# A change to a kernel

A Trainium2 kernel in Tile. Each change is traced through the code before it is run; then its result is given, and at the end why.

## The inputs

From the reference program:

~~~python
D_MODEL = 2048
BATCH = 1
SEQ = 512
DEPTH = 1
DEC_BATCH = 1
DEC_SEQ = 64
PAST_LEN = 512
CHUNK = 64
N_META = 16
MIX_WIDTH = D_MODEL
POOL_WIDTH = MIX_WIDTH // 2
POOL_WINDOWS = (2, 4, 8, 16)
POOL_GROUPS = len(POOL_WINDOWS)
POOL_GROUP_DIM = POOL_WIDTH // POOL_GROUPS
POOL_STATE = max(POOL_WINDOWS) - 1
ATTN_WIDTH = MIX_WIDTH - POOL_WIDTH
DIFF_HEADS = 8
V_DIM = ATTN_WIDTH // DIFF_HEADS
HALF_DIM = V_DIM // 2
QK_DIM = 2 * HALF_DIM
QK_WIDTH = DIFF_HEADS * QK_DIM
IN_WIDTH = POOL_WIDTH + 2 * QK_WIDTH + ATTN_WIDTH
ATT_SCALE = HALF_DIM ** -0.5
D_FF = -(-8 * D_MODEL // (3 * 256)) * 256
NUM_BUCKETS = 32
MAX_DISTANCE = 128
QB = 128
EPS = 1e-6
SUBLN_EPS = 1e-5
NEG_INF = -1e30
kernel_name = "hymba_pool_diffattn_stream_step"
_drawn_inputs = setup_inputs
def setup_inputs(seed: int = 0) -> dict:
    key = jax.random.key(seed)
    ks = jax.random.split(key, 24)
    f32 = jnp.float32
    nrm = lambda k, s, sc: jax.random.normal(k, s, f32) * sc
    gain = lambda k, s: 1.0 + 0.1 * jax.random.normal(k, s, f32)
    return {
        "x_prompt": nrm(ks[0], (BATCH, SEQ, D_MODEL), 1.0),
        "x_sample": nrm(ks[1], (DEC_BATCH, DEC_SEQ, D_MODEL), 1.0),
        "cache_k": nrm(ks[2], (DEPTH, DEC_BATCH, N_META + PAST_LEN, DIFF_HEADS, QK_DIM), 1.0),
        "cache_v": nrm(ks[3], (DEPTH, DEC_BATCH, N_META + PAST_LEN, DIFF_HEADS, V_DIM), 1.0),
        "state_pool": nrm(ks[4], (DEPTH, DEC_BATCH, POOL_STATE, POOL_WIDTH), 1.0),
        "meta": nrm(ks[5], (N_META, D_MODEL), 1.0),
        "g_mix": gain(ks[6], (DEPTH, D_MODEL)),
        "w_in": nrm(ks[7], (DEPTH, D_MODEL, IN_WIDTH), D_MODEL ** -0.5),
        "w_pool": nrm(ks[8], (DEPTH, POOL_GROUPS, POOL_GROUP_DIM, POOL_GROUP_DIM), POOL_GROUP_DIM ** -0.5),
        "pool_scale": gain(ks[9], (DEPTH, POOL_WIDTH)),
        "lambda_q1": nrm(ks[10], (DEPTH, HALF_DIM), 0.1),
        "lambda_k1": nrm(ks[11], (DEPTH, HALF_DIM), 0.1),
        "lambda_q2": nrm(ks[12], (DEPTH, HALF_DIM), 0.1),
        "lambda_k2": nrm(ks[13], (DEPTH, HALF_DIM), 0.1),
        "g_subln": gain(ks[14], (DEPTH, V_DIM)),
        "w_out": nrm(ks[15], (DEPTH, MIX_WIDTH, D_MODEL), MIX_WIDTH ** -0.5),
        "g_ffn": gain(ks[16], (DEPTH, D_MODEL)),
        "w_gate": nrm(ks[17], (DEPTH, D_MODEL, D_FF), D_MODEL ** -0.5),
        "w_up": nrm(ks[18], (DEPTH, D_MODEL, D_FF), D_MODEL ** -0.5),
        "w_down": nrm(ks[19], (DEPTH, D_FF, D_MODEL), D_FF ** -0.5),
        "rel_bias": nrm(ks[20], (NUM_BUCKETS, DIFF_HEADS), 0.5),
        "g_final": gain(ks[21], (D_MODEL,)),
    }
def setup_inputs(seed=0):
    import zlib
    import numpy as np
    out = dict(_drawn_inputs(seed))
    spreads = {}
    factors = {}
    for name, (base, spread) in spreads.items():
        noise = np.random.default_rng([zlib.crc32(name.encode()), seed]).standard_normal(out[name].shape)
        drawn = base * np.exp(spread * noise) if base else spread * noise
        out[name] = __import__('jax').numpy.asarray(drawn.astype(out[name].dtype))
    for name, factor in factors.items():
        out[name] = (out[name] * factor).astype(out[name].dtype)
    return out
~~~

## The kernel

This version passes the check below. Parts that the changes do not touch are left out, as marked.

~~~python
import math
from contextlib import ExitStack
import numpy as np
import concourse.bass as bass
import concourse.tile as tile
from concourse import mybir
from concourse.masks import make_identity
from concourse._compat import with_exitstack
F32 = mybir.dt.float32
F32R = mybir.dt.float32r
AF = mybir.ActivationFunctionType
ALU = mybir.AluOpType
AX = mybir.AxisListType
PSUM = bass.MemoryType.PSUM
DRAM = bass.MemoryType.DRAM
P = 128
D = 2048
KT = D // P
SEQ = 512
NM = 16
NS = 64
NP = NM + SEQ
NT = NP + NS
NQ = SEQ + NS
HEADS = 8
POOLW = 1024
STATE = 15
WINDOWS = (2, 4, 8, 16)
DFF = 5632
FT = DFF // P
EPS = 1e-6
SUBLN_EPS = 1e-5
LAMBDA_INIT = 0.8 - 0.6 * math.exp(0.0)
ATT_SCALE = 0.125
NEG = -1e30
RELW = 783
BIASW = 656
LOG_SHIFT = 2.0 ** -44
# ... lines 39 to 45 stand in the diff
def hymba_step(
    ctx: ExitStack, tc: tile.TileContext,
    x_prompt, x_sample, cache_k, cache_v, state_pool, meta, g_mix, w_in, w_pool,
    pool_scale, lq1, lk1, lq2, lk2, g_subln, w_out, g_ffn, w_gate, w_up, w_down,
    rel_bias, g_final, onehot,
    y_prompt, y_sample, k_prompt, v_prompt, pool_prompt, k_sample, v_sample, pool_sample,
):
    nc = tc.nc
    x_prompt, x_sample = x_prompt[0], x_sample[0]
    cache_k, cache_v = cache_k[0, 0], cache_v[0, 0]
    state_pool = state_pool[0, 0]
    y_prompt, y_sample = y_prompt[0], y_sample[0]
    k_prompt, v_prompt = k_prompt[0, 0], v_prompt[0, 0]
    k_sample, v_sample = k_sample[0, 0], v_sample[0, 0]
    pool_prompt, pool_sample = pool_prompt[0, 0], pool_sample[0, 0]
    def cols(v):
# ... lines 62 to 69 stand in the diff
    make_identity(nc, ident)
    ones_d = const.tile([P, P], F32, name="ones_d")
    nc.vector.memset(ones_d, 1.0 / D)
    ones_v = const.tile([P, P], F32, name="ones_v")
    nc.vector.memset(ones_v, 1.0 / P)
    ones1 = const.tile([P, P], F32, name="ones1")
    nc.vector.memset(ones1, 1.0)
    cst = const.tile([P, 4], F32, name="cst")
    nc.vector.memset(cst[:, 0:1], EPS * LOG_SHIFT)
    nc.vector.memset(cst[:, 1:2], SUBLN_EPS * LOG_SHIFT)
    nc.vector.memset(cst[:, 2:3], EXP_SHIFT)
    neglam = const.tile([P, 1], F32, name="neglam")
    def rsqrt_m2(y, ms, eps, eps_col, a, b):
        nc.scalar.activation(a, ms, AF.Ln, scale=LOG_SHIFT, bias=cst[:a.shape[0], eps_col:eps_col + 1])
        nc.scalar.activation(y, a, AF.Exp, scale=-0.5, bias=cst[:a.shape[0], 2:3])
        nc.vector.tensor_tensor(a, y, y, op=ALU.mult)
        nc.vector.scalar_tensor_tensor(b, ms, eps, a, op0=ALU.add, op1=ALU.mult)
        nc.vector.scalar_tensor_tensor(y, b, -3.0, y, op0=ALU.add, op1=ALU.mult)
    def split(hl, src, n):
        a = nc.scalar.activation(hl[:, 0, :n], src, AF.Copy)
        b = nc.vector.tensor_tensor(hl[:, 1, :n], src, hl.bitcast(F32)[:, 0, :n], op=ALU.subtract)
        return a, b
    def mm3(ps, w, x, first, last):
        nc.tensor.matmul(ps, lhsT=w(0), rhs=x(0), start=first, stop=False)
        nc.tensor.matmul(ps, lhsT=w(0), rhs=x(1), start=False, stop=False)
        nc.tensor.matmul(ps, lhsT=w(1), rhs=x(0), start=False, stop=last)
    def load_raw(src, k0, c0, nk=RK):
        raw = wts.tile([P, nk, P], F32, name="wraw", bufs=3)
        nc.sync.dma_start(out=raw, in_=src.rearrange("(k p) n -> p k n", p=P)[:, k0:k0 + nk, c0:c0 + P])
        return raw
    def load_w(src, k0, c0, nk=RK, gain=None, pool=None, tags=None, raw=None):
        raw = load_raw(src, k0, c0, nk) if raw is None else raw
        parts = []
        for i, kk in enumerate(range(0, nk, WK)):
            if pool is None:
                ws = wts.tile([P, 2, WK, P], F32R, name="ws", bufs=4)
            else:
                ws = pool.tile([P, 2, WK, P], F32R, name="ws", tag=tags)
            r, f = raw[:, kk:kk + WK], ws.bitcast(F32)
            if gain is None:
                nc.scalar.activation(ws[:, 0], r, AF.Copy)
                nc.vector.tensor_tensor(ws[:, 1], r, f[:, 0], op=ALU.subtract)
            else:
                for k in range(WK):
                    g = gain[:, k0 + kk + k:k0 + kk + k + 1]
                    nc.scalar.activation(ws[:, 0, k, :], r[:, k, :], AF.Copy, scale=g)
                    nc.vector.scalar_tensor_tensor(ws[:, 1, k, :], r[:, k, :], g, f[:, 0, k, :],
                                                   op0=ALU.mult, op1=ALU.subtract)
            parts.append(ws)
        return lambda i, k: parts[k // WK][:, i, k % WK, :]
    late = ctx.enter_context(ExitStack())
    ub0 = late.enter_context(tc.tile_pool(name="ub0", bufs=1))
    ubuf = [ub0.tile([P, NP + STATE + NS], F32, name=f"u{m}") for m in range(2)]
    S0 = NP + STATE
    mixb_stack = ExitStack()
    mixb = mixb_stack.enter_context(tc.tile_pool(name="mixb", bufs=1)).tile([P, HEADS, NQ], F32, name="mixb")
    w_next = {}
    def w_chunk(col, k0, raw=None):
        if (col, k0) not in w_next:
# ... lines 129 to 135 stand in the diff
    with tc.tile_pool(name="xraw", bufs=1, side="right") as xp, \
            tc.tile_pool(name="xps", bufs=2, space=PSUM) as xps:
        xr = xp.tile([P, 5, D], F32, name="xr")
        xg = x_prompt[P - NM:SEQ - NM].rearrange("(t p) c -> p t c", p=P)
        for c0, c1 in ((0, 256), (256, 512), (512, 1024), (1024, 1536), (1536, D)):
            cs = slice(c0, c1)
            nc.gpsimd.dma_start(out=xr[0:NM, 0, cs], in_=meta[:, cs])
            nc.sync.dma_start(out=xr[NM:P, 0, cs], in_=x_prompt[0:P - NM, cs])
            nc.sync.dma_start(out=xr[:, 1:4, cs], in_=xg[:, :, cs])
            nc.gpsimd.dma_start(out=xr[0:NM, 4, cs], in_=x_prompt[SEQ - NM:SEQ, cs])
            nc.sync.dma_start(out=xr[NM:80, 4, cs], in_=x_sample[:, cs])
            if c0 == W0AT:
                raw0 = load_raw(w_in[0], 0, POOLW + 1024)
        vrows = const.tile([42, P], F32, name="vrows")
        for r, v in ((0, g_mix[0]), (KT, g_ffn[0]), (2 * KT, pool_scale[0])):
            nc.scalar.dma_start(out=vrows[r:r + v.shape[0] // P], in_=v.rearrange("(k p) -> k p", p=P))
        nc.scalar.dma_start(out=vrows[40:42], in_=g_subln[0].partition_broadcast(2))
        vcols = const.tile([P, 42], F32, name="vcols")
        ps = pj.tile([P, 512], F32, name="pj")
        nc.tensor.transpose(out=ps[:, 0:42], in_=vrows, identity=ident[:42, :42])
        nc.vector.tensor_copy(vcols, ps[:, 0:42])
        gffn, psc, gsub0 = vcols[:, KT:2 * KT], vcols[:, 2 * KT:40], vcols[:, 40:41]
        gsub = const.tile([P, 1], F32, name="gsub")
        nc.vector.tensor_scalar(gsub, gsub0, -0.5 * (1.0 - LAMBDA_INIT), None, op0=ALU.mult)
        oh = xp.tile([32, RELW], F32, name="oh")
        tb = xp.tile([32, HEADS], F32, name="tb")
        t8 = xp.tile([HEADS, RELW], F32, name="t8")
# ... lines 163 to 165 left out
        for k in range(KT):
            if k in (0, 4):
                w_chunk(POOLW + 1024, 2 * k, raw0 if k == 0 else None)
            ps = xps.tile([P, NT], F32, name="xT")
            for t in range(5):
                rows = P if t < 4 else 80
                nc.tensor.transpose(out=ps[:, P * t:P * t + rows], in_=xr[:rows, t, k * P:k * P + P],
                                    identity=ident[:rows, :rows])
            xs[k] = act.tile([P, 2, NT], F32R, name=f"x{k}", tag="act")
            behind = split(xs[k], ps, NT)
            if k >= 5 and squares:
                t, c = squares.pop(0)
                rows = P if t < 4 else 80
                sq = xp.tile([P, 1024], F32, name="xsq", bufs=2)
                xc, acc = xr[:rows, t, c * 1024:c * 1024 + 1024], ssq[:rows, t, c:c + 1]
                if t < 3:
                    nc.scalar.activation(sq[:rows], xc, AF.Square, accum_out=acc)
                else:
                    nc.vector.tensor_tensor_reduce(sq[:rows], xc, xc, 1.0, 0.0, ALU.mult, ALU.add, acc)
        ms = st[:, 0, :]
        nc.vector.tensor_reduce(ms, ssq, axis=AX.X, op=ALU.add)
        nc.vector.tensor_scalar(ms, ms, 1.0 / D, None, op0=ALU.mult)
        rsqrt_m2(st[:, 1, :], ms, EPS, 0, st[:, 2, :], st[:, 3, :])
        nc.vector.tensor_scalar(ms, st[:, 1, :], -0.5, None, op0=ALU.mult)
        ps = xps.tile([P, NT], F32, name="xT")
        for t in range(5):
            rows = P if t < 4 else 80
            dg = xp.tile([P, P], F32, name="dg", bufs=2)
            nc.vector.tensor_scalar(dg, ident, st[:, 0, t:t + 1], None, op0=ALU.mult)
            nc.tensor.matmul(ps[:, P * t:P * t + rows], lhsT=ones1[:rows, :], rhs=dg[:rows, :rows], start=True, stop=True)
        nc.vector.tensor_copy(rstd_bc, ps)
        lv = xp.tile([P, 4, 64], F32, name="lv")
        for i, v in enumerate((lq1, lk1, lq2, lk2)):
            nc.gpsimd.dma_start(out=lv[:, i, :], in_=v[0].partition_broadcast(P))
        with tc.issue_after(behind[0].ins), tc.issue_after(behind[1].ins):
            lsum = xp.tile([P, 2], F32, name="lsum")
            lpr = xp.tile([P, 2, 64], F32, name="lpr")
            nc.vector.tensor_tensor(lpr[:, 0, :], lv[:, 0, :], lv[:, 1, :], op=ALU.mult)
# ... lines 204 to 208 left out
        for c0, c1 in ((0, 392), (392, RELW)):
            ps = pj.tile([P, 512], F32, name="pj")
# ... lines 211 to 216 left out
    slots = {}
# ... lines 218 to 224 left out
    def project(col, lo, after):
        n = (NT - lo) // 2
        ps = [pj.tile([P, 512], F32, name="pj") for _ in range(2)]
        for k0 in range(0, KT, RK):
# ... lines 229 to 233 left out
            for k in range(RK):
                kk = k0 + k
                for c in range(2):
                    c0 = lo + c * n
# ... lines 238 to 242 left out
    atn = atn_stack.enter_context(tc.tile_pool(name="atn", bufs=1, side="right"))
# ... lines 244 to 259 left out
    def split_k(dst, src, c0, n):
        cs, f = slice(c0, c0 + n), dst.bitcast(F32)
# ... lines 262 to 265 left out
    class Head:
        def __init__(self, h):
            self.h = h
            self.e, self.parts, self.o = {}, {}, {}
        def scaled(self, which, lo, after, scale=None):
            tmp = atn.tile([P, NT], F32, name="tmp", bufs=2)
# ... lines 272 to 287 left out
        def proj_q(self, after):
# ... lines 289 to 292 left out
            tmp = self.scaled(0, NM, after, ATT_SCALE)
            self.q = q = atn.tile([P, 3, NQ], F32R, name="q")
            for m in range(2):
                r, src = slice(64 * m, 64 * m + 64), tmp[64 * m:64 * m + 64, NM:NT]
# ... lines 297 to 339 left out
        def scores(self, j, m, ci):
            kt, rows = (self.kp, P) if j < 4 else (self.ks, NS)
            nk = 144 + P * j if j < 4 else NT
# ... lines 343 to 351 left out
            c0, c1 = ci * (nk // nch), (ci + 1) * (nk // nch)
# ... lines 353 to 400 left out
        def values(self, j0):
            n = 256 if j0 < 4 else NS
            ops = pso.tile([P, 512], F32, name="O")
            parts = self.parts[j0]
            o = mixb[:, self.h, P * j0:P * j0 + n]
            sq = atn.tile([P, 256], F32, name="sq", bufs=2)[:, :n]
            if j0 < 4:
                for pi, (t, rows, c, w) in enumerate(parts):
                    mm3(ops[:, c:n], lambda i: self.vp[:rows, i, t, :], lambda i: w[:rows, i, :], pi == 0, pi == len(parts) - 1)
                nc.scalar.activation(o, ops[:, :n], AF.Copy)
            else:
                for pi, (t, rows, c, w) in enumerate(parts):
                    nc.tensor.matmul(ops[:, 0:2 * n].rearrange("p (i q) -> p i q", i=2), lhsT=self.vs[:rows, 0, t, :],
                                     rhs=w[:rows], start=pi == 0, stop=False)
                    nc.tensor.matmul(ops[:, 0:n], lhsT=self.vs[:rows, 1, t, :], rhs=w[:rows, 0, :],
                                     start=False, stop=pi == len(parts) - 1)
                nc.scalar.activation(sq, ops[:, n:2 * n], AF.Copy)
                nc.vector.tensor_tensor(o, ops[:, 0:n], sq, op=ALU.add)
            nc.vector.tensor_tensor(sq, o, o, op=ALU.mult)
            self.o[j0] = o, sq, n
        def norm(self, j0):
            o, sq, n = self.o[j0]
            ps = ptile()[:, :n]
            nc.tensor.matmul(ps, lhsT=ones_v, rhs=sq, start=True, stop=True)
            y = atn.tile([P, 256], F32, name="ny")[:, :n]
            b = atn.tile([P, 256], F32, name="nb")[:, :n]
            rsqrt_m2(y, ps, SUBLN_EPS, 1, sq, b)
            nc.vector.scalar_tensor_tensor(o, o, gsub, y, op0=ALU.mult, op1=ALU.mult)
    def put_head(hd):
        s = clock[0]
        unit = s + 5
        for j in range(4):
            for m in range(2):
                for ci in range(1 if j < 3 else 2):
                    at(unit, lambda j=j, m=m, ci=ci: hd.scores(j, m, ci))
                    unit += 1
        at(s + 15, lambda: hd.wt_tiles(0, 0))
        at(s + 16, lambda: hd.wt_last(0))
        at(s + 21, hd.v_rows)
        at(s + 23, lambda: hd.wt_tiles(2, 0))
        at(s + 24, lambda: hd.wt_tiles(2, 2))
        at(s + 25, lambda: hd.wt_last(2))
        for u in range(4):
            at(s + 26 + u, lambda u=u: hd.scores(4, u // 2, u % 2))
        at(s + 27, hd.v_cache)
        at(s + 28, lambda: hd.values(0))
        at(s + 31, lambda: hd.values(2))
        at(s + 33, lambda: hd.norm(0))
        at(s + 35, lambda: hd.norm(2))
        at(s + 39, hd.wt_sample)
        at(s + 43, lambda: hd.values(4))
        at(s + 47, lambda: hd.norm(4))
    def w_col(which, h):
        return POOLW + 1024 * which + h * P
    for h in range(HEADS):
        hd = Head(h)
        hd.proj_k(w_col(0, h))
        at(clock[0] + 6, hd.k_rows)
        at(clock[0] + 10, hd.k_cache)
        hd.proj_q(w_col(2, h))
        put_head(hd)
        hd.proj_v(w_col(1, h + 1) if h < HEADS - 1 else 0)
    def proj_u(m):
        u = ubuf[m]
        for ps, c0, c1 in project(m * P, 0, (m + 1) * P if m < HEADS - 1 else None):
            ce = min(c1, NP)
            nc.vector.tensor_tensor(u[:, c0:ce], ps[:, :ce - c0], rstd_bc[:, c0:ce], op=ALU.mult)
            if c1 > NP:
                nc.vector.tensor_tensor(u[:, S0:S0 + NS], ps[:, NP - c0:NT - c0], rstd_bc[:, NP:NT], op=ALU.mult)
    for m in range(2):
        proj_u(m)
# ... lines 472 to 479 stand in the diff
    def mm_tile():
        return pz.tile([P, 512], F32, name="mm", tag="mm")
    mixs = [None] * KT
    def split_head(h):
        pool, n, tag = (mxb, NQ, f"mx{h}") if h < MXB else (act, NT, "act")
        mixs[HEADS + h] = pool.tile([P, 2, n], F32R, name=f"mx{h}", tag=tag)
        split(mixs[HEADS + h], mixb[:, h, :], NQ)
# ... lines 487 to 493 stand in the diff
        split_head(h)
    mixb_stack.close()
    def out_proj(m, k0):
        ps = [mm_tile() for _ in range(2)]
        w = load_w(w_out[0], k0, m * P)
        for k in range(HEADS):
            for c in range(2):
                mm3(ps[c][:, :288], lambda i: w(i, k), lambda i: mixs[k0 + k][:, i, c * 288:c * 288 + 288],
# ... lines 502 to 508 stand in the diff
    nc.vector.memset(stt, 0.0)
    nc.gpsimd.dma_start(out=stt[0:STATE], in_=state_pool)
    L = S0 + NS
    pooled = {}
    def pool_state(m):
        u = ubuf[m]
        ps = mm_tile()
        nc.tensor.transpose(out=ps[:, 0:NM], in_=stt[:, m * P:m * P + P], identity=ident[:NM, :NM])
        nc.vector.tensor_copy(u[:, NP:S0], ps[:, 0:STATE])
        ps = mm_tile()
        for j, c0 in enumerate((NP - NM, L - NM)):
            nc.tensor.transpose(out=ps[:NM, j * P:j * P + P], in_=u[:, c0:c0 + NM], identity=ident)
        pgs = plp.tile([NM, 2, P], F32, name="pgs")
        nc.scalar.activation(pgs, ps[:NM, 0:2 * P].rearrange("p (j e) -> p j e", e=P), AF.Copy)
        nc.gpsimd.dma_start(out=pool_prompt[:, m * P:m * P + P], in_=pgs[1:NM, 0, :])
        nc.gpsimd.dma_start(out=pool_sample[:, m * P:m * P + P], in_=pgs[1:NM, 1, :])
    def pool_means(m):
        u, win = ubuf[m], WINDOWS[m // 2]
        a = plp.tile([P, L], F32, name="pa")
        nc.gpsimd.tensor_tensor(a[:, 1:L], u[:, 1:L], u[:, 0:L - 1], op=ALU.add)
        sh = 2
        while sh < win:
            b = plp.tile([P, L], F32, name="pa")
            nc.gpsimd.tensor_tensor(b[:, 2 * sh - 1:L], a[:, 2 * sh - 1:L], a[:, sh - 1:L - sh], op=ALU.add)
            a, sh = b, 2 * sh
        p = plp.tile([P, NQ], F32, name="pp", bufs=1)
        for d0, c0, n in ((0, NM, SEQ), (SEQ, S0, NS)):
            nc.vector.scalar_tensor_tensor(p[:, d0:d0 + n], a[:, c0:c0 + n], 1.0 / win, u[:, c0:c0 + n],
                                           op0=ALU.mult, op1=ALU.subtract)
        pooled[m] = plp.tile([P, 2, NQ], F32R, name="phl")
        split(pooled[m], p, NQ)
    def pool_map(g):
        wp = plp.tile([P, 2, 256], F32, name="wpr", bufs=1)
        nc.gpsimd.dma_start(out=wp, in_=w_pool[0, g].rearrange("(k p) n -> p k n", p=P))
        wps = plp.tile([P, 2, 2, 256], F32R, name="wps", bufs=1)
        nc.scalar.activation(wps[:, 0], wp, AF.Copy)
        nc.vector.tensor_tensor(wps[:, 1], wp, wps.bitcast(F32)[:, 0], op=ALU.subtract)
        for dt in range(2):
            m = 2 * g + dt
            mixs[m] = act.tile([P, 2, NT], F32R, name=f"ma{m}", tag="act")
            for c in range(2):
                cs = slice(c * 288, c * 288 + 288)
                ps = mm_tile()[:, :288]
                for k in range(2):
                    mm3(ps, lambda i: wps[:, i, k, dt * P:dt * P + P], lambda i: pooled[2 * g + k][:, i, cs], k == 0, k == 1)
                nc.scalar.activation(mixs[m][:, 0, cs], ps, AF.Copy, scale=psc[:, m:m + 1])
                nc.vector.scalar_tensor_tensor(mixs[m][:, 1, cs], ps, psc[:, m:m + 1],
                                               mixs[m].bitcast(F32)[:, 0, cs], op0=ALU.mult, op1=ALU.subtract)
    for m in range(KT):
        out_proj(m, HEADS)
        if m < HEADS:
            pool_state(m)
        elif m % 2 == 0:
            g = (m - HEADS) // 2
            pool_means(2 * g)
            pool_means(2 * g + 1)
        if m > HEADS and m % 2:
# ... lines 566 to 648 stand in the diff
    nc.vector.memset(eps, EPS)
    wd = []
    for c0, c1, ends in ((256, NQ, (4, 8, 12, 16)), (0, 256, (4, 8, 12, 15, 16))):
        tiles = [(t0, min(P, c1 - t0)) for t0 in range(c0, c1, P)]
        ys = [fin.tile([P, D], F32, name=f"y{i}") for i in range(len(tiles))]
        sts = [fin.tile([P, 12], F32, name=f"yst{i}") for i in range(len(tiles))]
        def rows_out(m0, m1, part):
            nm, ds = m1 - m0, slice(m0 * P, m1 * P)
# ... lines 657 to 674 stand in the diff
        rows_out(m0, KT, part)
        part += 1
        for (t0, rows), y, s in zip(tiles, ys, sts):
            y, s = y[:rows], s[:rows]
            ms, sd, r, a = (s[:, 6 + i:7 + i] for i in range(4))
            nc.vector.tensor_reduce(ms, s[:, 0:part], axis=AX.X, op=ALU.add)
            nc.scalar.activation(sd, ms, AF.Sqrt, scale=1.0 / D, bias=eps[:rows])
            nc.vector.reciprocal(r, sd)
            nc.vector.tensor_scalar(ms, ms, 1.0 / D, EPS, op0=ALU.mult, op1=ALU.add)
            nc.vector.tensor_tensor(a, r, r, op=ALU.mult)
            nc.vector.tensor_scalar(a, a, ms, -3.0, op0=ALU.mult, op1=ALU.add)
            nc.vector.tensor_scalar(r, a, r, -0.5, op0=ALU.mult, op1=ALU.mult)
            dst = y_prompt[t0:t0 + rows] if t0 < SEQ else y_sample
            ds = slice(0, 1152)
            nc.vector.tensor_scalar(y[:, ds], y[:, ds], r, None, op0=ALU.mult)
            nc.sync.dma_start(out=dst[:, ds], in_=y[:, ds])
            ds = slice(1152, D)
            nc.scalar.activation(y[:, ds], y[:, ds], AF.Copy, scale=r)
            nc.scalar.dma_start(out=dst[:, ds], in_=y[:, ds])
_INS = ['x_prompt', 'x_sample', 'cache_k', 'cache_v', 'state_pool', 'meta', 'g_mix', 'w_in', 'w_pool',
        'pool_scale', 'lambda_q1', 'lambda_k1', 'lambda_q2', 'lambda_k2', 'g_subln', 'w_out', 'g_ffn',
        'w_gate', 'w_up', 'w_down', 'rel_bias', 'g_final']
# ... lines 697 to 707 left out
def kernel(**inputs):
# ... lines 709 to 714 left out
    for name, a in ins.items():
        arrays[f"in_{name}_dram"] = a
        args.append(nc.dram_tensor(f"in_{name}_dram", a.shape, mybir.dt.from_np(a.dtype), kind="ExternalInput").ap())
    for i, (shape, dtype) in enumerate(_OUTS):
        args.append(nc.dram_tensor(f"out_{i}_dram", shape, mybir.dt.from_np(np.dtype(dtype)), kind="ExternalOutput").ap())
# ... lines 720 to 723 left out
~~~

## The check

Each version is built for the chip and then run in the instruction-level simulator with its race detector on. The run must end, and the outputs must be finite and agree with the reference within bounds. A version can fail by a data race, a semaphore race, a deadlock, NaN or inf, wrong values, a read of memory that it has not written, or a refusal by the build. The simulator fills memory that was never written with NaN and refuses most reads of bytes that still belong to an earlier tile. Tile gives a tile its slot at its first write; tiles of one tag take their slots in the order in which the code first writes them, while other ready work may be reordered; a deadlock over slots is found when the kernel is built.

## Change 1, to the kernel above

~~~diff
--- before.py
+++ after.py
@@ -39,7 +39,6 @@
 EXP_SHIFT = -22.0 * math.log(2.0)
 WK = 4
 RK = 8
-FGROUPS = (8, 8, 8, 8, 8, 4)
 MXB = 3
 W0AT = 0
 @with_exitstack
@@ -62,8 +61,10 @@
         return v.rearrange("(k p) -> p k", p=P)
     const = ctx.enter_context(tc.tile_pool(name="const", bufs=1))
     dram = ctx.enter_context(tc.tile_pool(name="dram", bufs=1, space=DRAM))
-    act = ctx.enter_context(tc.tile_pool(name="act", bufs=KT))
-    wts = ctx.enter_context(tc.tile_pool(name="wts", bufs=3))
+    act_stack = ExitStack()
+    act = act_stack.enter_context(tc.tile_pool(name="act", bufs=KT))
+    wts_stack = ExitStack()
+    wts = wts_stack.enter_context(tc.tile_pool(name="wts", bufs=3))
     pj = ctx.enter_context(tc.tile_pool(name="pj", bufs=3, space=PSUM))
     nc.scalar.preload_act_table_set("natural_log_exp_and_others")
     ident = const.tile([P, P], F32, name="ident")
@@ -129,7 +130,7 @@
             w_next[col, k0] = load_w(w_in[0], k0, col, gain=vcols, raw=raw)
         return w_next[col, k0]
     xs = [None] * KT
-    rstd_bc = const.tile([P, NT], F32, name="rstd_bc")
+    rstd_bc = ub0.tile([P, NT], F32, name="rstd_bc")
     ssq = const.tile([P, 5, 2], F32, name="ssq")
     nc.vector.memset(ssq, 1.0)
     st = const.tile([P, 4, 5], F32, name="st")
@@ -472,8 +473,11 @@
     while slots:
         tick()
     atn_stack.close()
-    res = ctx.enter_context(tc.tile_pool(name="res", bufs=1, side="right"))
-    hraw = res.tile([P, KT, NQ], F32, name="hraw")
+    res_stack = ExitStack()
+    res = res_stack.enter_context(tc.tile_pool(name="res", bufs=1, side="right"))
+    hp = [res.tile([P, 2, NQ], F32, name=f"hp{j}") for j in range(KT // 2)]
+    def hrow(m):
+        return hp[m // 2][:, m % 2]
     mxb = late.enter_context(tc.tile_pool(name="mxb", bufs=1, side="right"))
     ubuf += [mxb.tile([P, NP + STATE + NS], F32, name=f"u{m}") for m in range(2, HEADS)]
     pz = ctx.enter_context(tc.tile_pool(name="pz", bufs=5, space=PSUM))
@@ -487,7 +491,7 @@
     for h in range(MXB):
         split_head(h)
     for k in range(KT):
-        nc.gpsimd.tensor_tensor(hraw[:, k, :], xs[k].bitcast(F32)[:, 0, NM:NT], xs[k].bitcast(F32)[:, 1, NM:NT], op=ALU.add)
+        nc.gpsimd.tensor_tensor(hrow(k), xs[k].bitcast(F32)[:, 0, NM:NT], xs[k].bitcast(F32)[:, 1, NM:NT], op=ALU.add)
     for m in range(2, HEADS):
         proj_u(m)
     for h in range(MXB, HEADS):
@@ -502,7 +506,7 @@
                     k == 0, k == HEADS - 1)
         for c in range(2):
             cs = slice(c * 288, c * 288 + 288)
-            nc.vector.tensor_tensor(hraw[:, m, cs], ps[c][:, :288], hraw[:, m, cs], op=ALU.add)
+            nc.vector.tensor_tensor(hrow(m)[:, cs], ps[c][:, :288], hrow(m)[:, cs], op=ALU.add)
     plp_stack = ExitStack()
     plp = plp_stack.enter_context(tc.tile_pool(name="plp", bufs=2, side="right"))
     stt = plp.tile([NM, POOLW], F32, name="stt", bufs=1)
@@ -566,83 +570,315 @@
             pool_map((m - HEADS) // 2)
     plp_stack.close()
     late.close()
-    ffn = ctx.enter_context(tc.tile_pool(name="ffn", bufs=2))
-    rstd_f = ffn.tile([P, NQ], F32, name="rstd_f", bufs=1)
-    hgp_stack = ExitStack()
-    hgp = hgp_stack.enter_context(tc.tile_pool(name="hgp", bufs=1, side="right"))
-    hg = []
-    acc = ffn.tile([P, NQ], F32, name="acc", bufs=1)
-    with tc.tile_pool(name="stat", bufs=2) as stat:
-        for m in range(KT):
-            out_proj(m, 0)
-            hm = hraw[:, m, :]
-            sq = acc if m == 0 else stat.tile([P, NQ], F32, name="sq")
-            nc.scalar.activation(sq, hm, AF.Square)
-            if m:
-                nc.gpsimd.tensor_tensor(acc, acc, sq, op=ALU.add)
-            t = act.tile([P, 2, NT], F32R, name=f"hg{m}", tag="act") if m < HEADS else \
-                hgp.tile([P, 2, NQ], F32R, name=f"hg{m}")
-            nc.scalar.activation(t[:, 0, :NQ], hm, AF.Copy, scale=gffn[:, m:m + 1])
-            nc.vector.scalar_tensor_tensor(t[:, 1, :NQ], hm, gffn[:, m:m + 1], t.bitcast(F32)[:, 0, :NQ],
-                                           op0=ALU.mult, op1=ALU.subtract)
-            hg.append(t)
-    ffx = ctx.enter_context(tc.tile_pool(name="ffx", bufs=1))
+    wts_stack.close()
+    TN = NQ // 2
+    ffa = ExitStack()
+    ext = ffa.enter_context(tc.tile_pool(name="ext", bufs=12, reuse_waits="tile"))
+    ffb = ExitStack()
+    wts = ffb.enter_context(tc.tile_pool(name="wts2", bufs=3, reuse_waits="tile"))
+    fs = ffb.enter_context(tc.tile_pool(name="fs", bufs=1, reuse_waits="tile"))
+    pre = fs.tile([P, NQ], F32, name="pre")
+    rp = fs.tile([P, NQ], F32, name="rp")
+    acc = fs.tile([P, NQ], F32, name="acc")
+    def xslot(shape, name):
+        return ext.tile(shape, F32, name=name, tag="ext")
+    accp = xslot([P, NQ], "accp")
+    for m in range(4, KT):
+        hm = hrow(m)
+        if m == 4:
+            nc.scalar.activation(accp, hm, AF.Square)
+            continue
+        sq = xslot([P, NQ], "sqp")
+        nc.scalar.activation(sq, hm, AF.Square)
+        nc.gpsimd.tensor_tensor(accp, accp, sq, op=ALU.add)
+    def halves():
+        return [(c, slice(c * TN, c * TN + TN)) for c in range(2)]
+    def pre_scale():
+        for c, cs in halves():
+            ps = pj.tile([P, 512], F32, name="pj")[:, :TN]
+            nc.tensor.matmul(ps, lhsT=ones_d, rhs=accp[:, cs], start=True, stop=True)
+            na, nb = xslot([P, TN], "na"), xslot([P, TN], "nb")
+            rsqrt_m2(pre[:, cs], ps, EPS, 0, na, nb)
+            nc.vector.scalar_tensor_tensor(rp[:, cs], ps, EPS, pre[:, cs], op0=ALU.add, op1=ALU.mult)
     def ffn_rstd():
-        for c in range(2):
-            cs = slice(c * 288, c * 288 + 288)
-            ps = pj.tile([P, 512], F32, name="pj")[:, :288]
+        for c, cs in halves():
+            ps = pj.tile([P, 512], F32, name="pj")[:, :TN]
             nc.tensor.matmul(ps, lhsT=ones_d, rhs=acc[:, cs], start=True, stop=True)
-            na = ffn.tile([P, 288], F32, name="g")
-            nb = ffn.tile([P, 288], F32, name="u")
-            rsqrt_m2(rstd_f[:, cs], ps, EPS, 0, na, nb)
-            nc.vector.tensor_scalar(rstd_f[:, cs], rstd_f[:, cs], -0.5, None, op0=ALU.mult)
-    def swiglu_tile(f, last):
-        pg = [mm_tile() for _ in range(2)]
-        for src in (w_gate, w_up):
-            if src is w_up:
-                if f == 0:
-                    ffn_rstd()
-                pu = [pj.tile([P, 512], F32, name="pj") for _ in range(2)]
-            pp = pg if src is w_gate else pu
-            for k0 in range(0, KT, RK):
-                w = load_w(src[0], k0, f * P)
-                for k in range(RK):
-                    kk = k0 + k
-                    for c in range(2):
-                        mm3(pp[c][:, :288], lambda i: w(i, k), lambda i: hg[kk][:, i, c * 288:c * 288 + 288],
-                            kk == 0, kk == KT - 1)
-        h2 = ffx.tile([P, 2, NQ], F32R, name=f"h2x{f}") if last else act.tile([P, 2, NT], F32R, name="h2", tag="act")
-        for c in range(2):
-            cs = slice(c * 288, c * 288 + 288)
-            g = ffn.tile([P, 288], F32, name="g")
-            nc.vector.tensor_tensor(g, pg[c][:, :288], rstd_f[:, cs], op=ALU.mult)
-            nc.scalar.activation(g, g, AF.Silu)
-            u = ffn.tile([P, 288], F32, name="u")
-            nc.vector.tensor_tensor(u, pu[c][:, :288], rstd_f[:, cs], op=ALU.mult)
-            nc.gpsimd.tensor_tensor(u, u, g, op=ALU.mult)
-            nc.scalar.activation(h2[:, 0, cs], u, AF.Copy)
-            nc.vector.tensor_tensor(h2[:, 1, cs], u, h2.bitcast(F32)[:, 0, cs], op=ALU.subtract)
-        return h2
-    def down(f0, h2):
-        n = len(h2)
-        for m in range(KT):
-            ps = [mm_tile() for _ in range(2)]
-            w = load_w(w_down[0], f0, m * P, nk=n)
-            for k in range(n):
-                for c in range(2):
-                    mm3(ps[c][:, :288], lambda i: w(i, k), lambda i: h2[k][:, i, c * 288:c * 288 + 288], k == 0, k == n - 1)
-            for c in range(2):
-                cs = slice(c * 288, c * 288 + 288)
-                nc.vector.tensor_tensor(hraw[:, m, cs], ps[c][:, :288], hraw[:, m, cs], op=ALU.add)
-    f0, n = 0, FGROUPS[-1]
-    for i, nf in enumerate(FGROUPS[:-1]):
-        h2 = [swiglu_tile(f0 + j, False) for j in range(nf)]
-        if i == len(FGROUPS) - 2:
-            h2x = [swiglu_tile(f0 + nf + j, True) for j in range(n)]
-            hgp_stack.close()
-        down(f0, h2)
-        f0 += nf
-    fin = ctx.enter_context(tc.tile_pool(name="fin", bufs=1, side="right"))
+            na, nb = xslot([P, TN], "na"), xslot([P, TN], "nb")
+            y = xslot([P, TN], "ny")
+            rsqrt_m2(y, ps, EPS, 0, na, nb)
+            nc.vector.scalar_tensor_tensor(rp[:, cs], y, -0.125, rp[:, cs], op0=ALU.mult, op1=ALU.mult)
+    hres = [dram.tile([P, 2, NQ], F32, name=f"hres{j}") for j in range(KT // 2)]
+    xc = [[None] * (KT // 4) for _ in range(7)]
+    xps = [None] * (KT // 2)
+    def xput(p, j, src):
+        jp = j // 2
+        if xc[p][jp] is None:
+            pool, tag = (act, "act") if p in (0, 1, 3, 5) else (ext, "ext")
+            xc[p][jp] = pool.tile([P, 2, 2, TN], F32R, name=f"xc{p}", tag=tag)
+        t = xc[p][jp][:, j % 2]
+        nc.scalar.activation(t[:, 0], src, AF.Copy)
+        nc.vector.tensor_tensor(t[:, 1], src, t.bitcast(F32)[:, 0], op=ALU.subtract)
+    def combine(j):
+        h = hp[j]
+        nc.gpsimd.dma_start(out=hres[j], in_=h)
+        x = h if j < KT // 2 - 1 else fs.tile([P, 2, NQ], F32, name="xlast")
+        for i in range(2):
+            nc.vector.scalar_tensor_tensor(x[:, i], h[:, i], gffn[:, 2 * j + i:2 * j + i + 1], pre,
+                                           op0=ALU.mult, op1=ALU.mult)
+        xps[j] = b = x.rearrange("p i (c t) -> p (i c) t", c=2)
+        t = xslot([P, 3, TN], "tt")
+        nc.vector.tensor_tensor(t[:, 1], b[:, 1], b[:, 0], op=ALU.subtract)
+        nc.vector.tensor_tensor(t[:, 0], b[:, 3], t[:, 1], op=ALU.subtract)
+        nc.vector.tensor_tensor(t[:, 2], b[:, 3], b[:, 1], op=ALU.subtract)
+        nc.vector.tensor_tensor(b[:, 1], b[:, 2], t[:, 0], op=ALU.subtract)
+        xput(0, j, b[:, 0])
+        xput(1, j, t[:, 0])
+        xput(2, j, t[:, 1])
+        xput(4, j, t[:, 2])
+    for m in range(KT):
+        out_proj(m, 0)
+        if m == 1:
+            pre_scale()
+        if m >= 3 and m % 2:
+            combine(m // 2 - 1)
+        hm = hrow(m)
+        sq = acc if m == 0 else xslot([P, NQ], "sq")
+        nc.scalar.activation(sq, hm, AF.Square)
+        if m:
+            nc.gpsimd.tensor_tensor(acc, acc, sq, op=ALU.add)
+    combine(KT // 2 - 1)
+    class Seven:
+        def __init__(self, src, j0, nj, c0, raws, tmp, splits, xs_, psum, evac):
+            self.src = src.rearrange("(j two p) n -> p two j n", p=P, two=2)[:, :, j0:j0 + nj, c0:c0 + 2 * P]
+            self.nj, self.raws, self.tmp, self.splits, self.xs_, self.psum, self.evac = nj, raws, tmp, splits, xs_, psum, evac
+            self.w, self.a = {}, None
+        def load(self):
+            if self.a is not None:
+                return
+            self.a = {}
+            for n, two, c in (("11", 0, 0), ("21", 0, 1), ("22", 1, 1), ("12", 1, 0)):
+                self.a[n] = t = self.raws(n)
+                nc.sync.dma_start(out=t, in_=self.src[:, two, :, c * P:c * P + P])
+        def prep(self, i):
+            a, tt = self.a, nc.vector.tensor_tensor
+            if i == 1:
+                self.t = t = self.tmp()
+                tt(t, a["21"], a["22"], op=ALU.add)
+                tt(a["21"], a["11"], a["21"], op=ALU.subtract)
+                tt(a["11"], t, a["11"], op=ALU.subtract)
+            elif i == 3:
+                tt(self.t, a["12"], a["11"], op=ALU.subtract)
+            src = (a["11"], a["11"], getattr(self, "t", None), a["12"], a["21"], getattr(self, "t", None), a["22"])[i]
+            self.w[i] = self.splits(src)
+        def product(self, i):
+            if i == 0:
+                self.b = self.psum()
+            bank, first = ((0, True), (1, True), (2, True), (0, False), (1, False), (2, False), (1, False))[i]
+            ps = self.b[bank]
+            for j in range(self.nj):
+                w, x = (lambda k: self.w[i](k, j)), (lambda k: self.xs_(i, j)[:, k, :])
+                nc.tensor.matmul(ps, lhsT=w(0), rhs=x(0), start=first and j == 0, stop=False, skip_group_check=True)
+                nc.tensor.matmul(ps, lhsT=w(0), rhs=x(1), start=False, stop=False, skip_group_check=True)
+                nc.tensor.matmul(ps, lhsT=w(1), rhs=x(0), start=False, stop=j == self.nj - 1, skip_group_check=True)
+            self.evac(self, i)
+    def run(seq, hooks=None, ahead=3):
+        steps = [(n, i) for n in range(len(seq)) for i in range(7)]
+        done = 0
+        for pos, (n, i) in enumerate(steps):
+            while done < len(steps) and done <= pos + ahead:
+                dn, di = steps[done]
+                seq[dn].load()
+                seq[dn].prep(di)
+                if di == 2 and dn + 1 < len(seq):
+                    seq[dn + 1].load()
+                done += 1
+            seq[n].product(i)
+            if hooks is not None:
+                hooks(n, i)
+    half_no = [0]
+    def split_halves(src):
+        parts = []
+        for k in range(0, 8, WK):
+            tag = "ws" if half_no[0] < 14 or half_no[0] % 7 < 4 else "wraw"
+            half_no[0] += 1
+            ws = wts.tile([P, 2, WK, P], F32R, name="ws", tag=tag, bufs=4 if tag == "ws" else 3)
+            nc.scalar.activation(ws[:, 0], src[:, k:k + WK], AF.Copy)
+            nc.vector.tensor_tensor(ws[:, 1], src[:, k:k + WK], ws.bitcast(F32)[:, 0], op=ALU.subtract)
+            parts.append(ws)
+        return lambda i, j: parts[j // WK][:, i, j % WK, :]
+    ffr = ExitStack()
+    def banks(pool, name, tag):
+        return [pool.tile([P, 512], F32, name=name, tag=tag)[:, :TN] for _ in range(3)]
+    def first_raw(n):
+        if n == "12":
+            return ext.tile([P, 8, P], F32, name="wrawx", tag="ext")
+        return wts.tile([P, 8, P], F32, name="wraw", bufs=3)
+    gates = {}
+    hd = [dram.tile([P, 2, NQ], F32, name=f"hd{j}") for j in range(FT // 2)]
+    def inner(s, i, out, scale):
+        A, B, C = s.b
+        tt = nc.vector.tensor_tensor
+        lo, hi = slice(0, TN), slice(TN, NQ)
+        if i == 0:
+            pu = fs.tile([P, 2, TN], F32, name="pu", tag="acc")
+            s.p1, s.u2 = pu[:, 0], pu[:, 1]
+            nc.scalar.activation(s.p1, A, AF.Copy)
+        elif i == 1:
+            tt(s.u2, B, s.p1, op=ALU.add)
+        elif i == 2:
+            s.t5 = fs.tile([P, TN], F32, name="t5", tag="pre")
+            tt(s.t5, C, s.p1, op=ALU.add)
+        elif i == 3:
+            tt(out[:, 0, lo], A, scale[:, 0, lo], op=ALU.mult)
+        elif i == 4:
+            tt(out[:, 1, hi], B, s.t5, op=ALU.add)
+        elif i == 5:
+            tt(out[:, 0, hi], C, s.u2, op=ALU.add)
+        else:
+            tt(out[:, 1, lo], B, s.p1, op=ALU.add)
+        if i == 6:
+            nc.gpsimd.tensor_tensor(out[:, 0, hi], out[:, 0, hi], scale[:, 0, hi], op=ALU.mult)
+            nc.gpsimd.tensor_tensor(out[:, 1], out[:, 1], scale[:, 1], op=ALU.mult)
+    def gate_evac(f):
+        def evac(s, i):
+            if i == 0:
+                gates[f] = fw.tile([P, 2, NQ], F32, name="g")
+            g = gates[f]
+            rpb = rp[:, None, :].to_broadcast([P, 2, NQ])
+            inner(s, i, g, rpb)
+            if i == 6:
+                nc.scalar.activation(g, g, AF.Silu)
+                nc.gpsimd.tensor_tensor(g, g, rpb, op=ALU.mult)
+        return evac
+    def up_evac(f):
+        def evac(s, i):
+            if i == 0:
+                s.ho = fw.tile([P, 2, NQ], F32, name="ho")
+            inner(s, i, s.ho, gates[f])
+            if i == 6:
+                nc.gpsimd.dma_start(out=hd[f], in_=s.ho)
+        return evac
+    def xs_ffn(i, j):
+        return xc[i][j // 2][:, j % 2]
+    seq = []
+    for f in range(FT // 2):
+        for src, evac in ((w_gate, gate_evac(f)), (w_up, up_evac(f))):
+            first = not seq
+            raws = first_raw if first else (lambda n: fw.tile([P, 8, P], F32, name="raw", bufs=5))
+            tmp = (lambda: ext.tile([P, 8, P], F32, name="wrawt", tag="ext")) if first else \
+                (lambda: fw.tile([P, 8, P], F32, name="wt"))
+            psum = (lambda: banks(pz, "mm", "mm")) if src is w_gate else (lambda: banks(pj, "pj", "pj"))
+            seq.append(Seven(src[0], 0, 8, f * 2 * P, raws, tmp, split_halves, xs_ffn, psum, evac))
+    seq[0].load()
+    for i in range(2):
+        seq[0].prep(i)
+    ffn_rstd()
+    for p, blk in ((3, 2), (5, 3), (6, 1)):
+        for j in range(KT // 2):
+            xput(p, j, xps[j][:, blk])
+    res_stack.close()
+    fw = ffr.enter_context(tc.tile_pool(name="fw", bufs=1, side="right", reuse_waits="tile"))
+    prep0 = seq[0].prep
+    seq[0].prep = lambda i: None if i < 2 else prep0(i)
+    run(seq)
+    ffb.close()
+    ffa.close()
+    act_stack.close()
+    ffr.close()
+    NB, DJ = 4, 5
+    dn = ExitStack()
+    hcp = ctx.enter_context(tc.tile_pool(name="hcp", bufs=26, reuse_waits="tile"))
+    yp = ctx.enter_context(tc.tile_pool(name="yp", bufs=1, side="right", reuse_waits="tile"))
+    dw = dn.enter_context(tc.tile_pool(name="dw", bufs=1, reuse_waits="tile"))
+    hc = {}
+    def hslot(name):
+        return hcp.tile([P, 2, 2, TN], F32R, name=name, tag="hc")
+    def h_operands(f):
+        s = dw.tile([P, 7, TN], F32, name="sx")
+        nc.sync.dma_start(out=s[:, 0:7:6, :], in_=hd[f][:, 0].rearrange("p (c t) -> p c t", c=2))
+        nc.sync.dma_start(out=s[:, 3:6:2, :], in_=hd[f][:, 1].rearrange("p (c t) -> p c t", c=2))
+        tt = nc.gpsimd.tensor_tensor
+        tt(s[:, 2], s[:, 6], s[:, 0], op=ALU.subtract)
+        tt(s[:, 1], s[:, 5], s[:, 2], op=ALU.subtract)
+        tt(s[:, 4], s[:, 5], s[:, 6], op=ALU.subtract)
+        tt(s[:, 6], s[:, 3], s[:, 1], op=ALU.subtract)
+        for q in range(4):
+            hc[f, q] = t = hslot(f"hc{q}")
+            n = 2 if q < 3 else 1
+            nc.scalar.activation(t[:, 0:n, 0], s[:, 2 * q:2 * q + n], AF.Copy)
+            nc.vector.tensor_tensor(t[:, 0:n, 1], s[:, 2 * q:2 * q + n], t.bitcast(F32)[:, 0:n, 0], op=ALU.subtract)
+    def split_block(src):
+        ws = dw.tile([P, 2, DJ, P], F32R, name="ws", bufs=3)
+        nc.scalar.activation(ws[:, 0], src, AF.Copy)
+        nc.vector.tensor_tensor(ws[:, 1], src, ws.bitcast(F32)[:, 0], op=ALU.subtract)
+        return lambda i, j: ws[:, i, j, :]
+    yt = []
+    for m in range(KT // 2):
+        y = yp.tile([P, 2, NQ], F32, name=f"y{m}")
+        nc.gpsimd.dma_start(out=y, in_=hres[m])
+        yt.append(y)
+    def hrow(m):
+        return yt[m // 2][:, m % 2]
+    def down_evac(m):
+        lo, hi = slice(0, TN), slice(TN, NQ)
+        y = yt[m]
+        def add(out, ps):
+            nc.vector.tensor_tensor(out, ps, out, op=ALU.add)
+        def evac(s, i):
+            A, B, C = s.b
+            if i == 0:
+                p1 = dw.tile([P, TN], F32, name="p1", bufs=2)
+                nc.scalar.activation(p1, A, AF.Copy)
+                y4 = y.rearrange("p i (c t) -> p (i c) t", c=2)[:, 1:4]
+                nc.gpsimd.tensor_tensor(y4, y4, p1[:, None, :].to_broadcast([P, 3, TN]), op=ALU.add)
+            elif i == 1:
+                add(y[:, 0, hi], B)
+            elif i == 2:
+                add(y[:, 1, hi], C)
+            elif i == 3:
+                add(y[:, 0, lo], A)
+            elif i == 4:
+                add(y[:, 1, hi], B)
+            elif i == 5:
+                add(y[:, 0, hi], C)
+            else:
+                add(y[:, 1, lo], B)
+        return evac
+    def xs_down(b):
+        return lambda i, j: hc[b * DJ + j, i // 2][:, i % 2]
+    seq = []
+    for b in range(NB):
+        for m in range(KT // 2):
+            psum = (lambda: banks(pz, "mm", "mm")) if m % 2 == 0 else (lambda: banks(pj, "pj", "pj"))
+            seq.append(Seven(w_down[0], b * DJ, DJ, m * 2 * P,
+                             lambda n: dw.tile([P, DJ, P], F32, name="raw", bufs=5),
+                             lambda: dw.tile([P, DJ, P], F32, name="wt"),
+                             split_block, xs_down(b), psum, down_evac(m)))
+    for j in range(DJ):
+        h_operands(j)
+    def hooks(n, i):
+        b, m = n // (KT // 2), n % (KT // 2)
+        if b == NB - 1:
+            return
+        f = (b + 1) * DJ
+        if (m, i) == (2, 0):
+            h_operands(f)
+        elif m == 7 and i in (1, 3, 4, 5):
+            h_operands(f + (1, 3, 4, 5).index(i) + 1)
+    run(seq, hooks)
+    dn.close()
+    wts = ctx.enter_context(tc.tile_pool(name="wts3", bufs=3, reuse_waits="tile"))
+    f0, n = 2 * NB * DJ, FT - 2 * NB * DJ
+    h2x = []
+    for k in range(n):
+        if k % 2 == 0:
+            t = wts.tile([P, 2, NQ], F32, name="hl", bufs=1)
+            nc.sync.dma_start(out=t, in_=hd[(f0 + k) // 2])
+        x = hcp.tile([P, 2, NQ], F32R, name="h2x", tag="hc")
+        split(x, t[:, k % 2], NQ)
+        h2x.append(x)
+    fin = ctx.enter_context(tc.tile_pool(name="fin", bufs=1, side="right", reuse_waits="tile"))
     gfin = fin.tile([P, D], F32, name="gfin")
     nc.gpsimd.dma_start(out=gfin, in_=g_final.partition_broadcast(P))
     eps = fin.tile([P, 1], F32, name="eps")
@@ -657,18 +893,18 @@
             for (t0, rows), y, s in zip(tiles, ys, sts):
                 pt = pj.tile([P, 512], F32, name="pj")[:rows, :nm * P]
                 for i in range(nm):
-                    nc.tensor.transpose(out=pt[:, i * P:i * P + P], in_=hraw[:, m0 + i, t0:t0 + rows], identity=ident)
+                    nc.tensor.transpose(out=pt[:, i * P:i * P + P], in_=hrow(m0 + i)[:, t0:t0 + rows], identity=ident)
                 jk = fin.tile([P, 512], F32, name="jk", bufs=2)[:rows, :nm * P]
                 nc.scalar.activation(jk, pt, AF.Square, accum_out=s[:rows, part:part + 1])
                 nc.vector.tensor_tensor(y[:rows, ds], pt, gfin[:rows, ds], op=ALU.mult)
         m0, part = 0, 0
         for m in range(KT):
             if len(wd) < KT:
-                wd.append(load_w(w_down[0], f0, m * P, nk=n, pool=act, tags="act"))
+                wd.append(load_w(w_down[0], f0, m * P, nk=n, pool=hcp, tags="hc"))
             ps = mm_tile()[:, :c1 - c0]
             for k in range(n):
                 mm3(ps, lambda i: wd[m](i, k), lambda i: h2x[k][:, i, c0:c1], k == 0, k == n - 1)
-            nc.vector.tensor_tensor(hraw[:, m, c0:c1], ps, hraw[:, m, c0:c1], op=ALU.add)
+            nc.vector.tensor_tensor(hrow(m)[:, c0:c1], ps, hrow(m)[:, c0:c1], op=ALU.add)
             if m == ends[part]:
                 rows_out(m0, m, part)
                 m0, part = m, part + 1
~~~

### Trace

1. Hunks in order. `FGROUPS` goes. `act` and `wts` move into their own stacks. `rstd_bc` moves from `const` to `ub0`. `hraw` becomes eight `hp` tiles read through `hrow`, in three places. The FFN is rebuilt: pools `ext` (12 slots), `wts2`, `fs` and `fw`; seven-product blocks over three PSUM banks; DRAM tiles `hres` and `hd`. The down projection is rebuilt over `hcp` (26 slots), `yp` and `dw`. The tail takes its last four blocks from `hd`, and `wd` moves to `hcp`.

2. Pool order. On the left stand const, act, wts, ub0, mixb. `mixb_stack` closes, then `late` (ub0), then `wts_stack`. Later act, ext, wts2, fs close as fs, wts2, ext, act. On the right, plp, mxb and res close in that order, and fw opens after res. `rstd_bc` is last read by `proj_u`, before `late.close()`. `load_raw` looks `wts` up when called, so `out_proj(m, 0)` uses `wts2` and the tail `wts3`.

3. Space in the FFN. act 16×4736 = 75776; ext 12×4608 = 55296; wts2 3×4096 + 4×4096 = 28672; fs pre, rp, acc 2304 each plus xlast 4608 = 11520; res 8×4608 = 36864. Sum 208128 against about 208 KiB. Printed const, rounded to 32: four 512 tiles, cst 32, neglam 32, ssq 64, st 96, vrows 512, vcols 192, gsub 32 = 3008. Total 211136, which leaves about 1,700. Any const tile in the left-out lines is unseen. fw is 4608+4608+5×4096+4096 = 33792, below res. Down phase: 119808+36864+41088 plus const fits.

4. Is the algebra right? With output block and input block as indices, `prep(1)` gives t = A21+A22 = S1, `a["21"]` = A11−A21 = S3, `a["11"]` = S1−A11 = S2; the A11 split was issued earlier and the overwrite is a tracked WAR. `prep(3)` gives t = A12−S2 = S4, after the split of S1. Operands by index: A11, S2, S1, A12, S3, S4, A22. In `combine`, t1 = B12−B11, t0 = B22−t1, t2 = B22−B12, b1 = B21−t0. The xs are B11, T2, T1, B21, T3, B22, −T4. All seven pairs are Winograd's.

5. Evacuation. Bank A holds P1, then P1+P2. B holds P6, then +P7, then −P4. C holds P5, then +P3. `inner`: u2 = P6+P1; t5 = P5+P1; out[0,lo] = A; out[1,hi] = P6+P7+t5; out[0,hi] = P5+P3+u2; out[1,lo] = B+P1. All four blocks match. Scaling is applied once each: [0,lo] at i=3, the other three at i=6.

6. Does `start=False` on products 3 to 6 accumulate? Each bank is its own tile, and products 0, 1, 2 clear and set the bits of its 288 columns. The Trainium skill's PSUM page says a matmul without first_mm adds where the bit is set, that last_mm has no effect, and that a synchronised read of a partial sum is allowed. The vector and scalar reads of the bank are tracked against the next product. This closes.

7. Scale. `rsqrt_m2` returns −2/σ. So pre = −2/σp, rp = −2σp, and the last multiply gives (−2/σ)(−0.125)(−2σp) = −0.5σp/σ. With x = −2hg/σp this gives hg/σ. The gate is multiplied by rp again after Silu, which supplies the factor for up. `accp` uses rows 4 to 15 before the second projection, but it cancels.

8. Who writes x? `combine(j)` runs at m = 2j+3, after both rows of the pair are complete and squared. `hres[j]` is read out first, then h is overwritten in place; both are tracked. j=7 uses `xlast` in fs, which outlives res.

9. act slots. In the second loop mixs[0..7] hold eight. xc0 and xc1 take eight. xc3 and xc5 take the eight freed after m=15. Sixteen fit.

10. ext slots, the tight one. Before `ffn_rstd`, xc2 and xc4 hold 8, wrawx 1, wrawt 1. na and ny make 12, and nb is first written while na is still its input: a thirteenth. Is that a cycle? wrawx ends with prep 3. Its ws halves 6, 7 need halves 2, 3 freed by product 1, which needs xc1, `mm` banks and prep 1 only. None needs nb, and these are other ready work. So nb gets the slot.

11. Then xc6 needs 4 beside 8 and wrawt: the last waits for prep 5, whose halves 10, 11 need product 3. Product 3 needs xc3 (act) and evac 0, which writes `pu` in acc's slot. acc ends with two matmuls into pj, three slots free. No step needs xc6. Evac 3 writes g into fw over hp's bytes and may wait for xc6, but prep 5 does not need evac 3. Product 6 alone needs xc6. No cycle.

12. fw raws: five slots. At di=2 the next block loads; 11' has a slot, 21' waits for prep 3, 22' for prep 4, 12' for prep 6, all of the current block. The middle blocks alternate ws and wraw by half_no%7, seven in rotation, starting at 14 with residue 0. The last block has no successor. g, ho, pu, t5 have one slot each, freed within their block before the next write.

13. PSUM: gates take 3 of 5 `mm`, ups 3 of 3 `pj`; eight banks. The next user's third bank waits on an earlier evacuation only.

14. Down. `s[:, 0:7:6]` is 0 and 6, `s[:, 3:6:2]` is 3 and 5; the Pool subtractions give T1, T2, T3, −T4 at 2, 1, 4, 6. The last slot of q=3 is unwritten, but i=6 reads index 0 only. y[1..3] gain P1, then [0,hi] gains P6 and P5+P3, [1,hi] gains P5 and P6+P7, [1,lo] the final B, [0,lo] A. y starts as `hres`. hcp: 20, then 24 at (2,0); at m=7, i=1, five q=0 tiles free, so 2+5−4 = 3, +5−4 = 4 after i=3, 0 after i=4, then five more before i=5's four.

15. Pool operands are all SBUF; each vector instruction takes at most one PSUM input. DRAM tiles `hd` and `hres` are written before their reads and tracked.

16. Tail: 22 pairs less 20 leave blocks 40 to 43, n=4. h2x 4 + wd 16 = 20 of 26. Space: 119808+10752+36864+about 37100+3008 is near 207500, under about 208 KiB by over 5 KiB.

17. Weighing: no certain fault was met. The riskiest new access is nb's first write with ext full. It closes on `src = (a["11"], a["11"], ..., a["12"], ...)[i]`, the split at prep 3 that frees wrawx without needing nb. The residual risks are unseen const bytes and the rounding of the seven-product form. The forecast is a pass.

Verdict before the run: it passes the check (chance of passing: 80 in 100).

### Result

The version passed the check. It also gave the right result on a Trainium2 chip.

## Why change 1 passed

A near version deadlocked:

~~~text
DeadlockException: Deadlock detected!
Tile ws_10072 (needed by I-10073, InstActivation from kernel.py::708) is waiting for a slot of tag 'ws' (without tag= or offset=, a tile's tag is its name) of pool 'wts2' (bufs=4); all of that tag's slots are held by ws_10004, ws_10007, ws_10040, ws_10043.
Tile xc6_9980 (needed by I-9981, InstActivation from kernel.py::620) is waiting for a slot of tag 'ext' of pool 'ext' (bufs=12); all of that tag's slots are held by wrawt_9893, xc2_8967, xc2_9255, xc2_9543, xc2_9831, xc4_8970, xc4_9258, xc4_9546, xc4_9834, xc6_9965, xc6_9970, xc6_9975.
[cut]
~~~

From that version to this one:

~~~diff
--- before.py
+++ after.py
@@ -671,6 +671,4 @@
                 tt(self.t, a["12"], a["11"], op=ALU.subtract)
             src = (a["11"], a["11"], getattr(self, "t", None), a["12"], a["21"], getattr(self, "t", None), a["22"])[i]
-            if i == 3:
-                pass
             self.w[i] = self.splits(src)
         def product(self, i):
@@ -681,7 +679,7 @@
             for j in range(self.nj):
                 w, x = (lambda k: self.w[i](k, j)), (lambda k: self.xs_(i, j)[:, k, :])
-                nc.tensor.matmul(ps, lhsT=w(0), rhs=x(0), start=first and j == 0, stop=False)
-                nc.tensor.matmul(ps, lhsT=w(0), rhs=x(1), start=False, stop=False)
-                nc.tensor.matmul(ps, lhsT=w(1), rhs=x(0), start=False, stop=j == self.nj - 1)
+                nc.tensor.matmul(ps, lhsT=w(0), rhs=x(0), start=first and j == 0, stop=False, skip_group_check=True)
+                nc.tensor.matmul(ps, lhsT=w(0), rhs=x(1), start=False, stop=False, skip_group_check=True)
+                nc.tensor.matmul(ps, lhsT=w(1), rhs=x(0), start=False, stop=j == self.nj - 1, skip_group_check=True)
             self.evac(self, i)
     def run(seq, hooks=None, ahead=3):
@@ -724,11 +722,11 @@
         lo, hi = slice(0, TN), slice(TN, NQ)
         if i == 0:
-            s.p1 = fw.tile([P, TN], F32, name="p1")
+            pu = fs.tile([P, 2, TN], F32, name="pu", tag="acc")
+            s.p1, s.u2 = pu[:, 0], pu[:, 1]
             nc.scalar.activation(s.p1, A, AF.Copy)
         elif i == 1:
-            s.u2 = fw.tile([P, TN], F32, name="u2")
             tt(s.u2, B, s.p1, op=ALU.add)
         elif i == 2:
-            s.t5 = fw.tile([P, TN], F32, name="t5")
+            s.t5 = fs.tile([P, TN], F32, name="t5", tag="pre")
             tt(s.t5, C, s.p1, op=ALU.add)
         elif i == 3:
~~~

The weakest place is the hand-over from `res` to `fw`. The `fw` tiles reuse the bytes of `hp`, which `xput(6, ...)` still reads. The fourth xc6 tile needs an `ext` slot, held by wrawt until the split of prep 5. That split needs two `ws` slots, freed by product 3. Product 3 writes bank A again, so it needs evacuation 0.

Here evacuation 0 writes `pu = fs.tile([P, 2, TN], F32, name="pu", tag="acc")`, whose slot is free after the `acc` matmuls, and `s.t5` takes the slot of `pre`. Neither waits for `hp`, so the chain ends.

In the near version `s.p1 = fw.tile(...)` closed the ring: p1, `hp` released, xc6, wrawt, prep 5, product 3, p1. The message names two links: ws_10072 waits on four `ws`, and xc6_9980 waits while wrawt_9893 and three xc6 hold slots. The held `ws` are likely halves 6 to 9, with half 10 waiting. The p1 link is cut off in the message and is read from the code.

That a tile waits for a free slot comes from the check and the message; that a first write into `fw` also waits for the last readers of `hp` is read from the order of the pools, as the printed message does not show it. `skip_group_check=True` has no part in this ring. The near version yields no program; this one was right on the chip.

The trace in hindsight. Step 11 decided it: it followed evacuation 0 into "`pu` in acc's slot".

Step 12 is false twice. "22' for prep 4, 12' for prep 6": prep 3 is the last use of both `a["11"]` and `a["12"]`, so two slots come free there and `a["21"]` frees the next at prep 4. "freed within their block": g is read by the up block through i=6, and ho by the DMA after it.

Step 17 called nb the riskiest. The near version got past nb to three xc6 tiles, so the tighter point was step 11's.

Step 3 left open any const tile in the left-out lines; the build settles the space. The pass also settles the rounding doubt.

To carry over. When a new pool reuses the bytes of a closed one, follow each first write into it back through the old tiles' last readers and the slots those readers need. Check that none of them needs a product that the write itself must let through.
